# A change to a kernel

A Trainium2 kernel in raw Bass. Each change is traced through the code before it is run; then its result is given, and at the end why.

## The inputs

From the reference program:

~~~python
D_MODEL = 1024
BATCH = 1
SEQ = 256
DEPTH = 1
LRU_HEADS = 8
LRU_WIDTH = D_MODEL // 2
LRU_HEAD_DIM = LRU_WIDTH // LRU_HEADS
LRU_CONV = 4
LRU_C = 8.0
ATTN_HEADS = 8
ATTN_WIDTH = D_MODEL // 2
HEAD_DIM = ATTN_WIDTH // ATTN_HEADS
MIX_WIDTH = LRU_WIDTH + ATTN_WIDTH
IN_WIDTH = 2 * LRU_WIDTH + 3 * ATTN_WIDTH
MOBA_BLOCK = 256
MOBA_TOPK = 3
Q_CHUNK = 32
D_FF = 2816
FFN_CONV = 3
EPS = 1e-6
kernel_name = 'hybrid_rglru_moba_convffn'
_drawn_inputs = setup_inputs
def setup_inputs(seed: int = 0) -> dict:
    key = jax.random.key(seed)
    ks = jax.random.split(key, 24)
    f32 = jnp.float32
    def nrm(k, shape, scale):
        return jax.random.normal(k, shape, f32) * scale
    def gain(k, n):
        return 1.0 + 0.05 * jax.random.normal(k, (DEPTH, n), f32)
    u = jax.random.uniform(ks[11], (DEPTH, LRU_WIDTH), f32, 0.9, 0.999)
    a_base = u ** (1.0 / LRU_C)
    return {
        'x': nrm(ks[0], (BATCH, SEQ, D_MODEL), 1.0),
        'mix_norm_g': gain(ks[1], D_MODEL),
        'w_in': nrm(ks[2], (DEPTH, D_MODEL, IN_WIDTH), D_MODEL ** -0.5),
        'lru_conv_w': nrm(ks[3], (DEPTH, LRU_CONV, LRU_WIDTH), LRU_CONV ** -0.5),
        'lru_conv_b': nrm(ks[4], (DEPTH, LRU_WIDTH), 0.02),
        'lru_w_a': nrm(ks[5], (DEPTH, LRU_HEADS, LRU_HEAD_DIM, LRU_HEAD_DIM), LRU_HEAD_DIM ** -0.5),
        'lru_b_a': nrm(ks[6], (DEPTH, LRU_WIDTH), 0.02),
        'lru_w_i': nrm(ks[7], (DEPTH, LRU_HEADS, LRU_HEAD_DIM, LRU_HEAD_DIM), LRU_HEAD_DIM ** -0.5),
        'lru_b_i': nrm(ks[8], (DEPTH, LRU_WIDTH), 0.02),
        'lru_lambda': jnp.log(a_base) - jnp.log1p(-a_base),
        'q_norm_g': gain(ks[9], HEAD_DIM),
        'k_norm_g': gain(ks[10], HEAD_DIM),
        'lru_out_g': gain(ks[12], LRU_WIDTH),
        'attn_out_g': gain(ks[13], ATTN_WIDTH),
        'w_out': nrm(ks[14], (DEPTH, MIX_WIDTH, D_MODEL), MIX_WIDTH ** -0.5),
        'ffn_norm_g': gain(ks[15], D_MODEL),
        'w_up': nrm(ks[16], (DEPTH, D_MODEL, 2 * D_FF), D_MODEL ** -0.5),
        'ffn_conv_w': nrm(ks[17], (DEPTH, FFN_CONV, 2 * D_FF), FFN_CONV ** -0.5),
        'ffn_conv_b': nrm(ks[18], (DEPTH, 2 * D_FF), 0.02),
        'w_down': nrm(ks[19], (DEPTH, D_FF, D_MODEL), D_FF ** -0.5),
    }
def setup_inputs(seed=0):
    import zlib
    import numpy as np
    out = dict(_drawn_inputs(seed))
    spreads = {}
    factors = {'lru_b_a': 21.553, 'lru_b_i': 8.0, 'ffn_conv_b': 4.836}
    for name, (base, spread) in spreads.items():
        noise = np.random.default_rng([zlib.crc32(name.encode()), seed]).standard_normal(out[name].shape)
        drawn = base * np.exp(spread * noise) if base else spread * noise
        out[name] = jnp.asarray(drawn.astype(out[name].dtype))
    for name, factor in factors.items():
        out[name] = (out[name] * factor).astype(out[name].dtype)
    return out
~~~

## The kernel

This version passes the check below. Parts that the changes do not touch are left out, as marked.

~~~python
from contextlib import ExitStack
import concourse.bass as bass
from concourse import mybir
F32 = mybir.dt.float32
F32R = mybir.dt.float32r
ACT = mybir.ActivationFunctionType
ALU = mybir.AluOpType
AX_X = mybir.AxisListType.X
P = 128
HALF = P // 2
D_MODEL = 1024
SEQ = 256
LRU_WIDTH = 512
LRU_HEADS = 8
LRU_HEAD_DIM = LRU_WIDTH // LRU_HEADS
LRU_CONV = 4
LRU_C = 8.0
ATTN_WIDTH = 512
HEADS = 8
HEAD_DIM = ATTN_WIDTH // HEADS
D_FF = 2816
FFN_CONV = 3
EPS = 1e-6
KC = D_MODEL // P
TT = SEQ // P
LC = LRU_WIDTH // P
STEPS = D_FF // P
UNIT = 1024
RAW = 6
RING = 6
WARM_UP = 11
F_CUT = 384
POOL_HEADS = 4
MASKED = -3.0e38
KEYS = [P, 2 * P]
KEY_AT = [0, P]
SCORES = sum(KEYS)
U_Q, U_K, U_X, U_Y, U_V, U_O = 0, 4, 8, 12, 16, 20
VECTOR_HI = (1, 0, 2, 17, 18, 20, 21, 19, 22, 31)
VECTOR_AHEAD = (20, 21, 22, 31)
U_FFN = 28
U_SPARE = U_FFN + 2
LOOP_STEPS = 4
PASSES = (STEPS - 2) // LOOP_STEPS
LOOP_UNITS = 3 * LOOP_STEPS
LAG = 2
PEELED = LAG + LOOP_STEPS
U_LAST = U_FFN + 3 * STEPS - 1
UNITS = U_LAST + 1
DMAS = UNITS // 2
assert LRU_WIDTH == ATTN_WIDTH
assert (STEPS - 2) % LOOP_STEPS == 0 and LOOP_UNITS % RING == 0 and LOOP_UNITS == 2 * RAW and UNITS % 2 == 0
def up_units(s):
    at = U_FFN + max(3 * s - 1, 0)
    return at, at + 1
def down_unit(s):
    return U_LAST if s == STEPS - 1 else U_FFN + 3 * s + 4
CONSUMED = list(range(U_FFN))
# ... lines 59 to 61 left out
USED = {u: n + 1 for n, u in enumerate(CONSUMED)}
assert sorted(USED) == list(range(UNITS))
HI_ORDER = ((0, 2), (0, 3), (1, 0), (1, 1), (1, 2), (1, 3), (0, 4), (0, 5), (1, 4), (1, 5),
            (0, 6), (0, 7), (1, 6), (1, 7))
LO_ORDER = ((0, 2), (0, 3), (1, 0), (1, 1), (1, 2), (1, 3), (0, 4), (1, 4), (0, 5), (1, 5),
            (0, 6), (1, 6), (0, 7), (1, 7))
LO_UNITS = (1, 0)
MIX_G, CONV_W, CONV_B, B_A, B_I, LAMBDA = 0, 8, 24, 28, 32, 36
LRU_G, ATTN_G, FFN_G, Q_G, K_G = 40, 44, 48, 56, 57
FFN_W, FFN_B = 58, 58 + FFN_CONV * 2 * STEPS
N_PAR = FFN_B + 2 * STEPS
def build_layer(nc, x, stream, params, gates, out):
    with ExitStack() as ctx:
        def sb(name, shape, dt=F32):
            return ctx.enter_context(nc.sbuf_tensor(name, shape, dt))
        def sem(name):
            return ctx.enter_context(nc.semaphore(name))
        bank = [ctx.enter_context(nc.psum_tensor(f"bank{b}", [P, 512], F32)) for b in range(8)]
# ... lines 80 to 92 left out
        ygate = sb("ygate", [P, LC, SEQ])
# ... lines 94 to 107 left out
        def flat(t):
            return t[:, :, :].rearrange("p c t -> p (c t)")
        prob_home = (*((flat(qk_tok), SCORES * j) for j in range(5)),
                     (flat(v_tok), 0), (flat(p_T), 7 * SCORES), (flat(v_tok), SCORES))
        probs = [tile[:, at:at + SCORES] for tile, at in prob_home]
# ... lines 113 to 146 left out
        hi_done, lo_done, unit_used = sem("hi_done"), sem("lo_done"), sem("unit_used")
# ... lines 148 to 156 left out
        gates_done, gates_read = sem("gates_done"), sem("gates_read")
# ... lines 158 to 167 left out
        scores, shifted, probs_done = sem("scores"), sem("shifted"), sem("probs_done")
# ... lines 169 to 178 left out
        tap_g, tap_v, prod_done, act_hi_done = sem("tap_g"), sem("tap_v"), sem("prod_done"), sem("act_hi_done")
        cross_out, joined_g, joined_v = sem("cross_out"), sem("joined_g"), sem("joined_v")
        chain = sem("chain")
        pool_chain = sem("pool_chain")
        down_done, final = sem("down_done"), sem("final")
        last_added = sem("last_added")
        def raw_unit(u):
            return raw[(u // 2) % RAW][:, UNIT * (u % 2):UNIT * (u % 2 + 1)]
        def hi_tile(u):
            return w_spare if u == U_SPARE else w_hi[u % RING]
        def by_chunk(tile):
            return tile[:, :].rearrange("p (kc n) -> p kc n", kc=KC)
        def up_bank(s, which):
            return bank[(0, 1, 6, 7)[2 * (s % 2) + which]]
        Q_ACC, K_ACC, X_ACC = bank[0:2], bank[2:4], bank[4:8]
        Y_ACC, V_ACC = bank[2:4], bank[4:6]
        QK_T = bank[0:4]
        S_BANK, P_BANK = (*bank[0:4], *bank[0:2], *bank[4:6]), (*bank[6:8], *bank[0:2])
        OUT_SUM, A_ACC = bank[5][:, 0:2 * TT], (bank[4], bank[2])
        Y_PIECES = ((0, slice(0, 512), bank[0][:, 0:512]), (0, slice(512, 1024), bank[1][:, 0:512]),
                    (1, slice(0, 512), bank[6][:, 0:512]), (1, slice(512, 1024), bank[7][:, 0:512]))
        A_PIECES = ((0, slice(0, 512), bank[2][:, 0:512]), (0, slice(512, 1024), bank[3][:, 0:512]),
                    (1, slice(0, 512), bank[4][:, 0:512]), (1, slice(512, 768), bank[5][:, 0:256]),
                    (1, slice(768, 1024), bank[7][:, 0:256]))
        DOWN = (bank[4], bank[5], bank[2], bank[3])
        END_PIECES = ((0, slice(0, 512), DOWN[0][:, 0:512]), (0, slice(512, 1024), DOWN[1][:, 0:512]),
                      (1, slice(0, 512), DOWN[2][:, 0:512]), (1, slice(512, 768), DOWN[3][:, 0:256]),
                      (1, slice(768, 1024), bank[1][:, 0:256]))
        def hi_count(u):
            return u + 1 - sum(v <= u for v in VECTOR_HI)
        def lo_count(u):
            return LO_UNITS.index(u) + 1 if u in LO_UNITS else u + 1
        def x_at(m, kc):
            tile, at = (bank[2 + kc % 4], kc // 4) if m == 0 else (bank[6 + kc // 4], kc % 4)
            return tile[:, P * at:P * (at + 1)]
        GATE_ORDER = (0, 2, 1, 3)
        def gate_acc(g, c):
            at = SEQ * (1 - c // 2)
            return X_ACC[2 * (c % 2) + g][:, at:at + SEQ]
        def f_at(m, kc):
            return bank[((2, 3, 6, 4), (2, 3, 4, 5))[m][kc % 4]][:, P * (kc // 4):P * (kc // 4 + 1)]
        def a_at(c):
            return A_ACC[c // 2][:, SEQ * (c % 2):SEQ * (c % 2 + 1)]
        def slope(h):
            return 2.0 ** (-8.0 * (h + 1) / HEADS)
        def at_pass(it, per, value):
            return value if it is None else it * per + value
        block = ctx.enter_context(nc.Block())
        @block.sync
        def _(sp):
            x_t = x[0].rearrange("(m p) d -> m p d", p=P)
            sp.dma_start(x_tok[:, 0, :], x_t[0]).then_inc(x_landed[0], 16)
            sp.dma_start(raw[0][:, :], stream[0]).then_inc(raw_landed[0], 16)
            sp.dma_start(x_tok[:, 1, :], x_t[1]).then_inc(x_landed[1], 16)
            sp.dma_start(par[:, :], params).then_inc(par_landed, 16)
            for n in range(1, RAW):
                sp.dma_start(raw[n][:, :], stream[n]).then_inc(raw_landed[n], 16)
            sp.wait_ge(unit_used, 2)
            def reload(n, units_split):
                sp.wait_ge(lo_done, units_split)
                if isinstance(n, int):
                    src = stream[n]
                else:
                    src = stream[bass.ds(n, 1)].rearrange("one p c -> (one p) c")
                return src
# ... lines 244 to 256 left out
        def _(pool):
# ... lines 258 to 273 left out
            pool.dma_start(w_gate.rearrange("p g c j -> p (g c j)"), gates).then_inc(gates_landed, 16)
            pool.wait_ge(dist_done, 1 + HEADS)
            for h in range(POOL_HEADS):
                pool.wait_ge(row_rec_done, h // 2 + 1)
                for m in range(TT):
                    part = probs[h][:, KEY_AT[m]:KEY_AT[m] + KEYS[m]]
                    pool.tensor_scalar(part, part, row_rec[:, h, m:m + 1], None, ALU.mult).then_inc(probs_scaled, 1)
        @block.scalar
        def _(act):
            def hi(u, it=None):
                act.wait_ge(raw_landed[(u // 2) % RAW], at_pass(it, 16, 16 * (u // 2 // RAW + 1)))
                if u >= RING and u != U_SPARE:
                    act.wait_ge(unit_used, at_pass(it, LOOP_UNITS, USED[u - RING]))
                act.activation(hi_tile(u)[:, :], raw_unit(u), ACT.Copy).then_inc(hi_done, 1)
            def his(*units):
                for u in units:
                    hi(u)
            act.wait_ge(consts, 1)
            act.activation(warm_out, eps, ACT.Sqrt).then_inc(warm, 1)
            def x_square(m, cols):
                act.wait_ge(x_landed[m], 16)
                act.activation(flat(ygate)[:, cols], x_tok[:, m, cols], ACT.Square,
                               accum_out=x_ss[:, m:m + 1]).then_inc(x_sq, 1)
            def x_root(m, bias):
                act.wait_ge(x_sq, m + 1)
                act.activation(x_rms[:, m:m + 1], x_ss[:, m:m + 1], ACT.Sqrt, bias=bias,
                               scale=1.0 / D_MODEL).then_inc(x_rms_done, 1)
            def x_scale(m):
                act.wait_ge(x_rec, m + 1)
                act.activation(x_norm[m][:, 0:F_CUT], x_tok[:, m, 0:F_CUT], ACT.Copy,
                               scale=x_rstd[:, m:m + 1]).then_inc(x_normed[m], 1)
            def x_ready(m, kc):
                act.wait_ge(xT[m], kc % 4 + 1 if m == 0 else kc // 4 + 1)
            def plain(kc):
                x_ready(0, kc)
                act.activation(h_plain[:, kc, 0:P], x_at(0, kc), ACT.Copy,
                               scale=mix_g[:, kc:kc + 1]).then_inc(plain_done, 1)
            def h_part(m, kc):
                x_ready(m, kc)
                if m == 0 and kc >= 6:
                    act.wait_ge(hT_lo, LO_ORDER.index((0, kc - 4)) + 1)
                act.activation(h_hi[:, kc, P * m:P * (m + 1)], x_at(m, kc), ACT.Copy,
                               scale=mix_g[:, kc:kc + 1]).then_inc(hT_hi, 1)
            def plain_hi(kc):
                act.wait_ge(plain_done, 2)
                act.activation(h_hi[:, kc, 0:P], h_plain[:, kc, 0:P], ACT.Copy).then_inc(hT_hi, 1)
# ... lines 320 to 337 left out
            act.wait_ge(par_landed, 16)
            def squares(g, acc, last_unit):
                act.wait_ge(unit_used, last_unit + 1)
                if g >= 1:
                    act.wait_ge(qk_sum, g)
                act.activation(sq_tok, acc[:, :], ACT.Square).then_inc(qk_sq, 1)
            def roots(g):
                act.wait_ge(qk_sum, g + TT)
                act.activation(qk_rms[:, g:g + TT, :], qk_ss[:, g:g + TT, :], ACT.Sqrt, bias=eps,
                               scale=1.0 / HEAD_DIM).then_inc(qk_rms_done, 1)
            def conv_first(c):
                act.wait_ge(unit_used, U_X + c + 1)
                w3 = CONV_W + (LRU_CONV - 1) * LC + c
                act.activation(xc[:, c, :], X_ACC[c][:, 0:SEQ], ACT.Identity, bias=par[:, CONV_B + c:CONV_B + c + 1],
                               scale=par[:, w3:w3 + 1]).then_inc(conv_base, 1)
            def exps(h):
                act.wait_ge(shifted, h + 1)
                for m in range(TT):
                    part = slice(KEY_AT[m], KEY_AT[m] + KEYS[m])
                    act.activation(probs[h][:, part], probs[h][:, part], ACT.Exp, scale=-1.0,
                                   bias=neg_max[:, h, m:m + 1],
                                   accum_out=row_sum[:, h, m:m + 1]).then_inc(probs_done, 1)
            def p_out(h):
                act.wait_ge(pT, h + 1)
                act.activation(p_T[:, h, :], P_BANK[h % 4][:, 0:SCORES], ACT.Copy).then_inc(pT_read, 1)
            squares(0, Q_ACC[0], U_K - 1)
            squares(1, Q_ACC[1], U_K - 1)
# ... lines 365 to 389 left out
            for n, c in enumerate(GATE_ORDER):
                act.wait_ge(gates_done, 2 * (n // 2) + 2)
                act.activation(gate_r[:, c, :], gate_acc(0, c), ACT.Sigmoid, bias=par[:, B_A + c:B_A + c + 1])
                for rows, swapped in ((slice(0, HALF), slice(HALF, P)), (slice(HALF, P), slice(0, HALF))):
                    ins = act.activation(gate_i[rows, c, :], gate_acc(1, c)[swapped, :], ACT.Sigmoid,
                                         bias=par[rows, B_I + c:B_I + c + 1])
                ins.then_inc(gates_read, 1)
            act.wait_ge(log_c_done, 1)
            act.wait_ge(gates_read, LC)
            for c in range(LC):
                act.activation(decay[:, c, :], gate_r[:, c, :], ACT.Exp, scale=log_c[:, c:c + 1])
                act.activation(tanh_a[:, c, :], gate_r[:, c, :], ACT.Tanh,
                               scale=log_c[:, c:c + 1]).then_inc(decay_done, 1)
                p_out(c)
            act.wait_ge(decay_done, LC)
            act.activation(flat(gate_r), flat(decay), ACT.Square).then_inc(a2_done, 1)
            for h in range(4, HEADS):
                exps(h)
            act.wait_ge(one_m_a2, 1)
            act.activation(flat(tanh_a), flat(tanh_a), ACT.Sqrt, scale=-1.0).then_inc(root_done, 1)
            for j in range(2):
                act.wait_ge(unit_used, U_Y + 2 * j + 2)
                act.activation(ygate[:, 2 * j:2 * j + 2, :], Y_ACC[j][:, :].rearrange("p (c t) -> p c t", c=2),
                               ACT.Gelu_apprx_tanh).then_inc(ygate_done, 1)
            for h in range(4, HEADS):
                p_out(h)
            def y_to_hi(c):
                act.activation(mix_hi[:, c, :], ygate[:, c, :], ACT.Copy,
                               scale=par[:, LRU_G + c:LRU_G + c + 1]).then_inc(y_hi, 1)
            def v_out(m):
                if m == 0:
                    act.wait_ge(v_half, 1)
                else:
                    act.wait_ge(unit_used, U_O)
                act.activation(v_tok[:, m, :], V_ACC[m][:, :], ACT.Copy).then_inc(v_ready, 1)
            v_out(0)
            v_out(1)
            act.wait_ge(y_done, 1)
            y_to_hi(0)
            y_to_hi(1)
            act.activation(y_sq, flat(ygate), ACT.Square).then_inc(y_sq_done, 1)
            y_to_hi(2)
            y_to_hi(3)
# ... lines 433 to 443 left out
            def f_square(i):
                m, cols, _ = A_PIECES[i]
                act.wait_ge(x2_done, i + 1)
                if i:
                    act.wait_ge(f_sq, i)
                act.activation(sq_tok[:, 0:cols.stop - cols.start], x_tok[:, m, cols], ACT.Square,
                               accum_out=f_ss[:, i:i + 1]).then_inc(f_sq, 1)
            def f_norm(m):
                last = (1, len(A_PIECES) - 1)[m]
                act.wait_ge(f_added, (1, 3)[m])
                act.wait_ge(f_sq, last + 1)
                act.activation(f_rms[:, m:m + 1], f_ss[:, last:last + 1], ACT.Sqrt, bias=f_sum[:, m:m + 1],
                               scale=1.0 / D_MODEL).then_inc(f_rms_done, 1)
                act.wait_ge(f_rec, m + 1)
                act.activation(x_norm[m][:, 0:F_CUT], x_tok[:, m, 0:F_CUT], ACT.Copy,
                               scale=f_rstd[:, m:m + 1]).then_inc(f_normed, 1)
            def f_part(m, kc):
                tok = slice(P * m, P * (m + 1))
                act.wait_ge(fT, 4 * m + kc % 4 + 1)
                if kc >= 4:
                    act.wait_ge(fT_lo, KC * m + kc - 4 + 1)
                act.activation(h_hi[:, kc, tok], f_at(m, kc), ACT.Copy,
                               scale=par[:, FFN_G + kc:FFN_G + kc + 1]).then_inc(fT_hi, 1)
# ... lines 467 to 478 left out
            def ffn_cross(s, which, it=None):
                act.wait_ge(unit_used, at_pass(it, LOOP_UNITS, USED[up_units(s)[which]]))
                act.activation(cross[which][s % 2], up_bank(s, which)[:, SEQ:2 * SEQ], ACT.Copy).then_inc(cross_out, 1)
            def ffn_base(s, which, it=None):
                act.wait_ge((joined_g, joined_v)[which], at_pass(it, LOOP_STEPS, s + 1))
                if s >= 2:
                    act.wait_ge(prod_done, at_pass(it, LOOP_STEPS, s - 1))
                col = at_pass(it, LOOP_STEPS, s + which * STEPS)
                act.activation((conv_g, conv_v)[which][s % 2], joined[which][s % 2], ACT.Identity,
                               bias=par[:, bass.ds(col + FFN_B, 1)],
                               scale=par[:, bass.ds(col + (FFN_W + 4 * STEPS), 1)]).then_inc(up_base, 1)
            def ffn_gelu(s, it=None):
                act.wait_ge(conv_g_done, at_pass(it, LOOP_STEPS, s + 1))
                act.activation(gelu_g[s % 2], conv_g[s % 2], ACT.Gelu_apprx_tanh).then_inc(gelu_done, 1)
            def ffn_act_hi(s, it=None):
                act.wait_ge(prod_done, at_pass(it, LOOP_STEPS, s + 1))
                if s >= 2:
                    act.wait_ge(unit_used, at_pass(it, LOOP_UNITS, USED[down_unit(s - 2)]))
                act.activation(act_hi[:, s % 2, :], prod[s % 2], ACT.Copy).then_inc(act_hi_done, 1)
            def ffn_step(t, it=None):
                g, v = up_units(t)
                if t > LAG:
                    hi(down_unit(t - LAG), it)
                    hi(g, it)
                ffn_cross(t - 1, 0, it)
                hi(v, it)
                ffn_cross(t - 1, 1, it)
                ffn_base(t - 1, 0, it)
                ffn_act_hi(t - 2, it)
                ffn_base(t - 1, 1, it)
                ffn_gelu(t - 1, it)
# ... lines 510 to 531 left out
        def _(dve):
            links = [0]
            def link(ins):
                links[0] += 1
                ins.then_inc(chain, 1)
                dve.wait_ge(chain, links[0])
            def hi(u):
                dve.wait_ge(raw_landed[(u // 2) % RAW], 16 * (u // 2 // RAW + 1))
                if u >= RING:
                    dve.wait_ge(unit_used, u - RING + 1)
                dve.tensor_copy(w_hi[u % RING][:, :], raw_unit(u)).then_inc(own_hi, 1)
            def lo(u, it=None):
                if u in VECTOR_HI:
                    if u >= RING and u not in VECTOR_AHEAD:
                        hi(u)
                    dve.wait_ge(own_hi, VECTOR_HI.index(u) + 1)
                else:
                    dve.wait_ge(hi_done, at_pass(it, LOOP_UNITS, hi_count(u)))
                if u == U_SPARE:
                    dve.wait_ge(unit_used, USED[u - RING])
                dve.tensor_tensor(w_lo[u % RING][:, :], raw_unit(u), hi_tile(u)[:, :].bitcast(F32),
                                  ALU.subtract).then_inc(lo_done, 1)
            def los(*units):
                for u in units:
                    lo(u)
            def x_reciprocal(m):
                dve.wait_ge(x_rms_done, m + 1)
                dve.reciprocal(x_rstd[:, m:m + 1], x_rms[:, m:m + 1]).then_inc(x_rec, 1)
            def x_scale(m):
                dve.wait_ge(x_rec, m + 1)
                dve.tensor_scalar(x_norm[m][:, F_CUT:D_MODEL], x_tok[:, m, F_CUT:D_MODEL], x_rstd[:, m:m + 1], None,
                                  ALU.mult).then_inc(x_normed[m], 1)
            def x_square(m):
                dve.wait_ge(x_landed[m], 16)
                half = x_tok[:, m, 0:512]
                link(dve.tensor_tensor_reduce(flat(tanh_a)[:, 0:512], half, half, 1.0, 0.0, ALU.mult,
                                              ALU.add, x_part))
                dve.tensor_scalar(x_mean, x_part, 1.0 / D_MODEL, EPS, ALU.mult, ALU.add).then_inc(x_mean_done, 1)
            def h_part(m, kc):
                done = HI_ORDER.index((m, kc)) + 1
                dve.wait_ge(hT_hi, done if m == 0 else HI_ORDER.index((1, 4 * (kc // 4) + 3)) + 1)
                tok = slice(P * m, P * (m + 1))
                dve.scalar_tensor_tensor(h_lo[:, kc, tok], x_at(m, kc), mix_g[:, kc:kc + 1],
                                         h_hi[:, kc, tok].bitcast(F32), ALU.mult, ALU.subtract).then_inc(hT_lo, 1)
            def plain_lo(kc):
                dve.wait_ge(hT_hi, len(HI_ORDER) + kc + 1)
                dve.tensor_tensor(h_lo[:, kc, 0:P], h_plain[:, kc, 0:P], h_hi[:, kc, 0:P].bitcast(F32),
                                  ALU.subtract).then_inc(hT_lo, 1)
# ... lines 580 to 601 left out
            plain_lo(1)
            dve.wait_ge(dist_done, 1 + HEADS)
            dve.wait_ge(par_landed, 16)
            dve.tensor_scalar(q_scale, q_scale, par[:, Q_G:Q_G + 1], None, ALU.mult).then_inc(q_scale_done, 1)
            los(4, 5, 6, 7, 8)
            def head_sums(g):
                dve.wait_ge(qk_sq, g + 1)
                dve.tensor_reduce(qk_ss[:, g, :], sq_tok.rearrange("p (h d) -> p h d", h=HEADS), AX_X,
                                  ALU.add).then_inc(qk_sum, 1)
            def head_norms(g, acc):
                dve.wait_ge(qk_rms_done, g // TT + 1)
                link(dve.reciprocal(qk_rstd[:, g:g + TT, :], qk_rms[:, g:g + TT, :]))
                for m in range(TT):
                    dve.tensor_tensor(qk_tok[:, g + m, :].rearrange("p (h d) -> p h d", h=HEADS),
                                      acc[m][:, :].rearrange("p (h d) -> p h d", h=HEADS),
                                      qk_rstd[:, g + m, :].unsqueeze(2).to_broadcast([P, HEADS, HEAD_DIM]),
                                      ALU.mult).then_inc(qk_norm, 1)
            def conv_rest(c):
                dve.wait_ge(conv_base, c + 1)
                for back in range(1, LRU_CONV):
                    col = CONV_W + (LRU_CONV - 1 - back) * LC + c
                    tap = dve.scalar_tensor_tensor(xc[:, c, back:SEQ], X_ACC[c][:, 0:SEQ - back],
                                                   par[:, col:col + 1], xc[:, c, back:SEQ], ALU.mult, ALU.add)
                    if back < LRU_CONV - 1:
                        link(tap)
                tap.then_inc(conv_done, 1)
            def shift(h):
                dve.wait_ge(scores, h + 1)
                if h == 0:
                    dve.wait_ge(dist_done, 1)
                for m in range(TT):
                    part = slice(KEY_AT[m], KEY_AT[m] + KEYS[m])
                    ins = dve.tensor_tensor_reduce(probs[h][:, part], S_BANK[h][:, part],
                                                   neg_dist[:, 2 * P - KEYS[m]:2 * P], -slope(h), 3.4e38, ALU.add,
                                                   ALU.min, neg_max[:, h, m:m + 1])
                ins.then_inc(shifted, 1)
            def row_reciprocals(h):
                dve.wait_ge(probs_done, TT * (h + 2))
                dve.reciprocal(row_rec[:, h:h + 2, :], row_sum[:, h:h + 2, :]).then_inc(row_rec_done, 1)
            def row_scale(h):
                dve.wait_ge(probs_done, TT * (h + 1))
                link(dve.reciprocal(row_rec[:, h, :], row_sum[:, h, :]))
                for m in range(TT):
                    part = probs[h][:, KEY_AT[m]:KEY_AT[m] + KEYS[m]]
                    dve.tensor_scalar(part, part, row_rec[:, h, m:m + 1], None, ALU.mult).then_inc(vector_scaled, 1)
            head_sums(0)
            head_sums(1)
            head_norms(0, Q_ACC)
# ... lines 650 to 681 left out
            shift(7)
            dve.wait_ge(gates_read, LC)
            dve.wait_ge(conv_done, LC)
            dve.tensor_tensor(flat(gate_i), flat(gate_i), flat(xc), ALU.mult).then_inc(lru_in, 1)
# ... lines 686 to 704 left out
            dve.wait_ge(scan_done, LC)
            dve.tensor_tensor(flat(ygate), flat(tanh_a), flat(ygate), ALU.mult).then_inc(y_done, 1)
            los(20)
            def y_to_lo(c):
                dve.wait_ge(y_hi, c + 1)
                dve.scalar_tensor_tensor(mix_lo[:, c, :], ygate[:, c, :], par[:, LRU_G + c:LRU_G + c + 1],
                                         mix_hi[:, c, :].bitcast(F32), ALU.mult, ALU.subtract).then_inc(mix_ready, 1)
            def chunk_sums(pairs, sums, sq, done):
                link(dve.tensor_tensor(pairs, sq[:, 0:512], sq[:, 512:1024], ALU.add))
                dve.tensor_tensor(sums, pairs[:, 0:SEQ], pairs[:, SEQ:2 * SEQ], ALU.add).then_inc(done, 1)
# ... lines 715 to 725 left out
            for c in range(LC):
                dve.wait_ge(a_hi, 2 if c < 2 else LC)
                dve.scalar_tensor_tensor(mix_lo[:, LC + c, :], a_at(c), par[:, ATTN_G + c:ATTN_G + c + 1],
                                         mix_hi[:, LC + c, :].bitcast(F32), ALU.mult, ALU.subtract).then_inc(mix_ready, 1)
# ... lines 730 to 733 left out
            def y_add(i):
                m, cols, acc = Y_PIECES[i]
                if i == len(Y_PIECES) - 1:
                    dve.wait_ge(unit_used, U_O + LC)
                else:
                    dve.wait_ge(wy_done, i + 1)
                dve.scalar_tensor_tensor(x_tok[:, m, cols], acc, y_rstd[:, m:m + 1], x_tok[:, m, cols],
                                         ALU.mult, ALU.add).then_inc(y_added, 1)
# ... lines 742 to 745 left out
            def f_add(i):
                m, cols, acc = A_PIECES[i]
                if i == len(A_PIECES) - 1:
                    dve.wait_ge(unit_used, U_FFN)
                else:
                    dve.wait_ge(wout_done, i + 1)
                dve.scalar_tensor_tensor(x_tok[:, m, cols], acc, a_rstd[:, m:m + 1], x_tok[:, m, cols],
                                         ALU.mult, ALU.add).then_inc(x2_done, 1)
            def f_mean(i):
                m = A_PIECES[i][0]
                dve.wait_ge(f_sq, i + 1)
                if i in (0, 2):
                    dve.tensor_scalar(f_sum[:, m:m + 1], f_ss[:, i:i + 1], 1.0 / D_MODEL, EPS, ALU.mult,
                                      ALU.add).then_inc(f_added, 1)
                else:
                    dve.wait_ge(f_added, 2)
                    dve.scalar_tensor_tensor(f_sum[:, m:m + 1], f_ss[:, i:i + 1], 1.0 / D_MODEL, f_sum[:, m:m + 1],
                                             ALU.mult, ALU.add).then_inc(f_added, 1)
            def f_norm(m):
                dve.wait_ge(f_rms_done, m + 1)
                dve.reciprocal(f_rstd[:, m:m + 1], f_rms[:, m:m + 1]).then_inc(f_rec, 1)
                dve.wait_ge(f_rec, m + 1)
                dve.tensor_scalar(x_norm[m][:, F_CUT:D_MODEL], x_tok[:, m, F_CUT:D_MODEL], f_rstd[:, m:m + 1], None,
                                  ALU.mult).then_inc(f_normed, 1)
            def f_part(m, kc):
                tok = slice(P * m, P * (m + 1))
                dve.wait_ge(fT_hi, KC * m + kc + 1)
                dve.scalar_tensor_tensor(h_lo[:, kc, tok], f_at(m, kc), par[:, FFN_G + kc:FFN_G + kc + 1],
                                         h_hi[:, kc, tok].bitcast(F32), ALU.mult, ALU.subtract).then_inc(fT_lo, 1)
# ... lines 775 to 792 left out
            def ffn_join(s, which, it=None):
                dve.wait_ge(cross_out, at_pass(it, 2 * LOOP_STEPS, 2 * s + which + 1))
                dve.tensor_tensor(joined[which][s % 2], up_bank(s, which)[:, 0:SEQ], cross[which][s % 2],
                                  ALU.add).then_inc((joined_g, joined_v)[which], 1)
            def ffn_taps(s, which, tapped, done, it=None):
                dve.wait_ge(up_base, at_pass(it, 2 * LOOP_STEPS, 2 * s + which + 1))
                acc, col = (conv_g, conv_v)[which][s % 2], at_pass(it, LOOP_STEPS, s + which * STEPS)
                dve.scalar_tensor_tensor(acc[:, 1:SEQ], joined[which][s % 2][:, 0:SEQ - 1],
                                         par[:, bass.ds(col + (FFN_W + 2 * STEPS), 1)], acc[:, 1:SEQ],
                                         ALU.mult, ALU.add).then_inc(tapped, 1)
                dve.wait_ge(tapped, at_pass(it, LOOP_STEPS, s + 1))
                dve.scalar_tensor_tensor(acc[:, 2:SEQ], joined[which][s % 2][:, 0:SEQ - 2],
                                         par[:, bass.ds(col + FFN_W, 1)], acc[:, 2:SEQ],
                                         ALU.mult, ALU.add).then_inc(done, 1)
            def ffn_prod(s, it=None):
                count = at_pass(it, LOOP_STEPS, s + 1)
                dve.wait_ge(gelu_done, count)
                dve.wait_ge(conv_v_done, count)
                dve.tensor_tensor(prod[s % 2], gelu_g[s % 2], conv_v[s % 2], ALU.mult).then_inc(prod_done, 1)
            def ffn_act_lo(s, it=None):
                dve.wait_ge(act_hi_done, at_pass(it, LOOP_STEPS, s + 1))
                dve.tensor_tensor(act_lo[:, s % 2, :], prod[s % 2], act_hi[:, s % 2, :].bitcast(F32),
                                  ALU.subtract).then_inc(act_ready, 1)
            def ffn_step(t, it=None):
                g, v = up_units(t)
                if t > LAG:
                    lo(down_unit(t - LAG), it)
                    lo(g, it)
                ffn_join(t - 1, 0, it)
                lo(v, it)
                ffn_join(t - 1, 1, it)
                ffn_taps(t - 1, 0, tap_g, conv_g_done, it)
                ffn_act_lo(t - 2, it)
                ffn_taps(t - 1, 1, tap_v, conv_v_done, it)
                ffn_prod(t - 1, it)
# ... lines 828 to 847 left out
            ffn_act_lo(STEPS - 1)
            dve.wait_ge(unit_used, USED[down_unit(STEPS - 3)])
            last = x_tok[:, TT - 1, 768:1024]
            dve.tensor_tensor(last, last, DOWN[3][:, 256:512], ALU.add).then_inc(last_added, 1)
            for i, (m, cols, acc) in enumerate(END_PIECES):
                dve.wait_ge(down_done, i + 1)
                if i == len(END_PIECES) - 1:
                    dve.wait_ge(last_added, 1)
                dve.tensor_tensor(x_tok[:, m, cols], x_tok[:, m, cols], acc, ALU.add).then_inc(final, 1)
        @block.tensor
        def _(pe):
            def three(acc, lhs_hi, lhs_lo, rhs_hi, rhs_lo, first, last, lo_ready=None, resumed=False):
                pe.matmul(acc, lhs_hi, rhs_hi, start=first, stop=False, skip_group_check=resumed)
                pe.matmul(acc, lhs_hi, rhs_lo, start=False, stop=False, skip_group_check=resumed)
                if lo_ready is not None:
                    pe.wait_ge(*lo_ready)
                return pe.matmul(acc, lhs_lo, rhs_hi, start=False, stop=last, skip_group_check=resumed)
            def split(u, it=None):
                pe.wait_ge(lo_done, at_pass(it, LOOP_UNITS, lo_count(u)))
            def cols_unit(u, acc, it=None, h_ready=None):
                split(u, it)
                whi, wlo = by_chunk(w_hi[u % RING]), by_chunk(w_lo[u % RING])
                for kc in range(KC):
                    if h_ready is not None:
                        pe.wait_ge(h_ready, KC + kc + 1)
                    ins = three(acc, whi[:, kc, :], wlo[:, kc, :], h_hi[:, kc, :], h_lo[:, kc, :],
                                kc == 0, kc == KC - 1)
                ins.then_inc(unit_used, 1)
            def rows_product(u, kc, m, banks):
                cols, tok = slice(512 * (kc % 2), 512 * (kc % 2 + 1)), slice(P * m, P * (m + 1))
                return three(banks[m][:, :], h_hi[:, kc, tok], h_lo[:, kc, tok],
                             w_hi[u % RING][:, cols], w_lo[u % RING][:, cols], kc == 0, kc == KC - 1)
            def first_product(m, kc):
                u, cols, tok = kc // 2, slice(512 * (kc % 2), 512 * (kc % 2 + 1)), slice(P * m, P * (m + 1))
                pe.wait_ge(own_hi, VECTOR_HI.index(u) + 1)
                pe.wait_ge(hT_hi, HI_ORDER.index((m, kc)) + 1)
                pe.matmul(Q_ACC[m][:, :], h_hi[:, kc, tok], w_hi[u][:, cols], start=False, stop=False)
                split(u)
                pe.matmul(Q_ACC[m][:, :], h_hi[:, kc, tok], w_lo[u][:, cols], start=False, stop=False)
                pe.wait_ge(hT_lo, LO_ORDER.index((m, kc)) + 1)
                return pe.matmul(Q_ACC[m][:, :], h_lo[:, kc, tok], w_hi[u][:, cols], start=False, stop=False)
            def rows_unit(u, first_unit, banks):
                split(u)
                for kc in (2 * (u - first_unit), 2 * (u - first_unit) + 1):
                    for m in range(TT):
                        ins = rows_product(u, kc, m, banks)
                ins.then_inc(unit_used, 1)
            def q_plain(kc):
                pe.wait_ge(raw_landed[0], 16)
                pe.wait_ge(plain_done, kc + 1)
                return pe.matmul(Q_ACC[0][:, :], h_plain[:, kc, 0:P],
                                 raw_unit(0)[:, 512 * kc:512 * (kc + 1)], start=kc == 0, stop=False)
            def q_part(m, kc, h_part, w_part, first=False, last=False):
                cols, tok, at = slice(512 * (kc % 2), 512 * (kc % 2 + 1)), slice(P * m, P * (m + 1)), kc // 2
                return pe.matmul(Q_ACC[m][:, :], h_part[:, kc, tok], w_part[at][:, cols], start=first, stop=last)
# ... lines 903 to 918 left out
            def down_like(u, banks, m, n, lhs_hi, lhs_lo, first, last, lo_ready):
                tok = slice(P * m, P * (m + 1))
                return three(banks[2 * m + n][:, :], lhs_hi[:, tok], lhs_lo[:, tok],
                             w_hi[u % RING][:, 512 * n:512 * (n + 1)], w_lo[u % RING][:, 512 * n:512 * (n + 1)],
                             first, last, lo_ready, 2 * m + n == 3)
            def warm_up(products, tile):
                for _ in range(products):
                    pe.matmul(tile[:, 0:P], ones[:, :], ones[:, :], start=True, stop=True)
# ... lines 927 to 929 left out
            def transpose_x(m):
                pe.wait_ge(x_normed[m], 2)
                for group in (((0, 4), (1, 5), (2, 6), (3, 7)), (range(0, 4), range(4, 8)))[m]:
                    for kc in group:
                        ins = pe.transpose(x_at(m, kc), x_norm[m][:, P * kc:P * (kc + 1)], ident[:, :])
                    ins.then_inc(xT[m], 1)
            transpose_x(0)
            q_plain(0)
            q_plain(1)
            first_product(0, 2)
            first_product(0, 3)
            transpose_x(1)
            q_by_kind(((1, 0), (1, 1), (1, 2), (1, 3))).then_inc(unit_used, 2)
            for u in (2, 3):
                q_by_kind(((0, 2 * u), (0, 2 * u + 1), (1, 2 * u), (1, 2 * u + 1))).then_inc(unit_used, 1)
            pe.wait_ge(hT_lo, len(LO_ORDER) + 2)
            def transpose_qk(c):
                for g in range(2 * TT):
                    ins = pe.transpose(QK_T[c][:, P * g:P * (g + 1)], qk_tok[:, g, P * c:P * (c + 1)], ident[:, :])
                ins.then_inc(qkT, 1)
            def score_part(h, m):
                c, rows_h = h // 2, slice(HEAD_DIM * (h % 2), HEAD_DIM * (h % 2 + 1))
                return pe.matmul(S_BANK[h][:, KEY_AT[m]:KEY_AT[m] + KEYS[m]],
                                 q_T[rows_h, c, P * m:P * (m + 1)], k_T[rows_h, c, 0:KEYS[m]],
                                 start=True, stop=True)
            def score_pair(h):
                if h == 0:
                    pe.wait_ge(qkT_read, LC)
                elif h == 4:
                    pe.wait_ge(shifted, 2)
                elif h == 6:
                    pe.wait_ge(gates_read, 2)
                for m in range(TT):
                    for j in range(2):
                        ins = score_part(h + j, m)
                        if m == TT - 1:
                            ins.then_inc(scores, 1)
            def transpose_p(h):
                if h < POOL_HEADS:
                    pe.wait_ge(probs_scaled, TT * (h + 1))
                else:
                    pe.wait_ge(vector_scaled, TT * (h - POOL_HEADS + 1))
                if h == 0:
                    pe.wait_ge(gates_read, LC)
                if h == 2:
                    pe.wait_ge(shifted, 6)
                if h >= 4:
                    pe.wait_ge(pT_read, h - 3)
                for b in range(SCORES // P):
                    ins = pe.transpose(P_BANK[h % 4][:, P * b:P * (b + 1)], probs[h][:, P * b:P * (b + 1)],
                                       ident[:, :])
                ins.then_inc(pT, 1)
            def gates_product(c):
                pe.wait_ge(conv_done, LC)
                even, odd = slice(0, HALF), slice(HALF, P)
                for g, rows, cols in ((0, even, even), (1, odd, even), (1, even, odd), (0, odd, odd)):
                    ins = pe.matmul(gate_acc(g, c)[cols, :], w_gate[rows, g, c, rows], xc[rows, c, :], start=True,
                                    stop=True)
                ins.then_inc(gates_done, 1)
            def y_unit(c):
                cols_unit(U_Y + c, Y_ACC[c // 2][:, SEQ * (c % 2):SEQ * (c % 2 + 1)])
            pe.wait_ge(hi_done, hi_count(U_K))
            for kc in range(2):
                for m in range(TT):
                    cols, tok = slice(512 * kc, 512 * (kc + 1)), slice(P * m, P * (m + 1))
                    pe.matmul(K_ACC[m][:, :], h_hi[:, kc, tok], w_hi[U_K][:, cols], start=kc == 0, stop=False)
            split(U_K)
            for kc in range(2):
                for m in range(TT):
                    cols, tok = slice(512 * kc, 512 * (kc + 1)), slice(P * m, P * (m + 1))
                    pe.matmul(K_ACC[m][:, :], h_hi[:, kc, tok], w_lo[U_K][:, cols], start=False, stop=False)
                    ins = pe.matmul(K_ACC[m][:, :], h_lo[:, kc, tok], w_hi[U_K][:, cols], start=False, stop=False)
            ins.then_inc(unit_used, 1)
            for j in range(1, 4):
                rows_unit(U_K + j, U_K, K_ACC)
            cols_unit(U_X, X_ACC[0][:, 0:SEQ])
            cols_unit(U_X + 1, X_ACC[1][:, 0:SEQ])
            pe.wait_ge(qk_norm, 2 * TT)
            for c in range(LC):
                transpose_qk(c)
            cols_unit(U_X + 2, X_ACC[2][:, 0:SEQ])
            score_pair(0)
            score_pair(2)
            cols_unit(U_X + 3, X_ACC[3][:, 0:SEQ])
            pe.wait_ge(shifted, 4)
            y_unit(0)
            pe.wait_ge(gates_landed, 16)
            for c in GATE_ORDER:
                gates_product(c)
            y_unit(1)
            score_pair(4)
            score_pair(6)
            y_unit(2)
            for h in range(4):
                transpose_p(h)
            y_unit(3)
            pe.wait_ge(shifted, HEADS)
            rows_unit(U_V, U_V, V_ACC)
            rows_unit(U_V + 1, U_V, V_ACC)
            for h in range(4, HEADS):
                transpose_p(h)
            rows_unit(U_V + 2, U_V, V_ACC)
            split(U_V + 3)
            for m in range(TT):
                for k in range(2):
                    kc, cols, tok = KC - 2 + k, slice(512 * k, 512 * (k + 1)), slice(P * m, P * (m + 1))
                    at = (U_V + 3) % RING
                    ins = three(V_ACC[m][:, :], h_hi[:, kc, tok], h_lo[:, kc, tok],
                                w_hi[at][:, cols], w_lo[at][:, cols], False, k == 1)
                ins.then_inc((v_half, unit_used)[m], 1)
            def out_sums():
                pe.wait_ge(y_chunks, 1)
                pe.wait_ge(a_chunks, 1)
                for n, squares in enumerate((y_sq_sum, a_sq_sum)):
                    for m in range(TT):
                        ins = pe.matmul(OUT_SUM[:, TT * n + m:TT * n + m + 1], squares[:, P * m:P * (m + 1)],
                                        ones[:, 0:1], start=True, stop=True)
                ins.then_inc(out_sum, 1)
            def out_piece(u, piece, first, last):
                kc, (m, cols, acc) = u - U_O, piece
                tok = slice(P * m, P * (m + 1))
                pe.wait_ge(mix_ready, kc + 1)
                return three(acc, mix_hi[:, kc, tok], mix_lo[:, kc, tok], w_hi[u % RING][:, cols],
                             w_lo[u % RING][:, cols], kc == first, kc == last)
            def y_piece(u, i):
                return out_piece(u, Y_PIECES[i], 0, LC - 1)
            def a_piece(u, i):
                return out_piece(u, A_PIECES[i], LC, KC - 1)
            def attend(h, m):
                half, v_head = slice(HEAD_DIM * (h % 2), HEAD_DIM * (h % 2 + 1)), slice(HEAD_DIM * h, HEAD_DIM * (h + 1))
                queries, at = slice(P * m, SEQ), KEY_AT[m] if m == 0 else 2 * P
                return pe.matmul(a_at(h // 2)[half, queries], v_tok[:, m, v_head], p_T[:, h, at:at + SEQ - P * m],
                                 start=m == 0 and h // 2 % 2 == 0, stop=m == TT - 1, skip_group_check=True)
            pe.wait_ge(pT_read, HEADS)
            pe.wait_ge(v_ready, 1)
            for h in range(HEADS):
                attend(h, 0)
            pe.wait_ge(v_ready, TT)
            for h in range(HEADS):
                ins = attend(h, 1)
                if h % 4 == 3:
                    ins.then_inc(o_done, 1)
            pe.wait_ge(shifted, HEADS)
            for j in range(LC):
                if j == LC - 1:
# ... lines 1075 to 1077 left out
                for i in range(len(Y_PIECES)):
                    ins = y_piece(u, i)
                    if j == LC - 1 and i < len(Y_PIECES) - 1:
                        ins.then_inc(wy_done, 1)
                ins.then_inc(unit_used, 1)
            pe.wait_ge(mix_ready, KC)
            pe.wait_ge(out_rms_done, 1)
            def transpose_f(m):
                pe.wait_ge(f_normed, 2 * m + 2)
                for group in ((0, 4), (1, 5), (2, 6), (3, 7)):
                    if group == (3, 7):
                        pe.wait_ge(x2_done, 3 if m == 0 else 4)
                    for k in group:
                        ins = pe.transpose(f_at(m, k), x_norm[m][:, P * k:P * (k + 1)], ident[:, :])
                    ins.then_inc(fT, 1)
# ... lines 1093 to 1098 left out
            for i in range(2, len(A_PIECES)):
                for j in range(LC, KC):
# ... lines 1101 to 1103 left out
                    if i == len(A_PIECES) - 1:
                        ins.then_inc(unit_used, 1)
                if i < len(A_PIECES) - 1:
                    ins.then_inc(wout_done, 1)
# ... lines 1108 to 1115 left out
                def high(kc):
                    pe.wait_ge(fT_lo, KC * m + kc + 1)
                    pe.matmul(out, whi[:, kc, :], h_both[:, kc, :, tok], start=m == 0 and kc == 0, stop=False,
                              skip_group_check=True)
                return high
            def early_low(s, which):
                u = up_units(s)[which]
                wlo, acc = by_chunk(w_lo[u % RING]), up_bank(s, which)
                split(u)
                for kc in range(KC):
                    ins = pe.matmul(acc[:, 0:SEQ], wlo[:, kc, :], h_hi[:, kc, :], start=False, stop=kc == KC - 1,
                                    skip_group_check=True)
                ins.then_inc(unit_used, 1)
            gate0, value0 = early_high(0, 0, 0), early_high(0, 1, 0)
            for chunks in (range(6), (6, 7)):
# ... lines 1131 to 1152 left out
            def ffn_up(s, it=None):
                for which, u in enumerate(up_units(s)):
# ... lines 1155 to 1162 left out
                    for kc in range(KC):
                        ins = pe.matmul(acc[:, 0:SEQ], wlo[:, kc, :], h_hi[:, kc, :], start=False, stop=kc == KC - 1)
                    ins.then_inc(unit_used, 1)
            def ffn_down(s, it=None):
                u = down_unit(s)
                split(u, it)
                pe.wait_ge(act_ready, at_pass(it, LOOP_STEPS, s + 1))
                for m in range(TT):
                    for n in range(2):
                        ins = down_like(u, DOWN, m, n, act_hi[:, s % 2, :], act_lo[:, s % 2, :],
                                        s == 0, 2 * m + n == 3, None)
                ins.then_inc(unit_used, 1)
            def ffn_end():
                def product(i, s, first=False):
                    m, cols, acc = END_PIECES[i]
                    tok, u = slice(P * m, P * (m + 1)), down_unit(s)
                    return three(acc, act_hi[:, s % 2, tok], act_lo[:, s % 2, tok], w_hi[u % RING][:, cols],
                                 w_lo[u % RING][:, cols], first, s == STEPS - 1,
                                 (act_ready, STEPS) if s == STEPS - 1 else None, i == 3)
# ... lines 1182 to 1203 left out
    def by_channels(w, col, width, n):
        part = w[:, col:col + width].reshape(KC, P, n, P)
        return part.transpose(2, 1, 0, 3).reshape(n, P, UNIT)
    def by_rows(w, n):
        per = UNIT // w.shape[1]
        return w.reshape(n, per, P, w.shape[1]).transpose(0, 2, 1, 3).reshape(n, P, UNIT)
# ... lines 1210 to 1217 left out
    units = np.concatenate([
        by_rows(w_in[:, 1024:1536], 4),
        by_rows(w_in[:, 1536:2048], 4),
        by_channels(w_in, 0, LRU_WIDTH, LC),
        by_channels(w_in, LRU_WIDTH, LRU_WIDTH, LC),
        by_rows(w_in[:, 2048:2560], 4),
# ... lines 1224 to 1237 left out
def kernel(**inputs):
# ... lines 1239 to 1244 left out
    for name, a in lay_out({k: _np.asarray(a) for k, a in inputs.items()}, _np).items():
        a = _np.ascontiguousarray(a)
        arrays[f"in_{name}_dram"] = a
        args.append(nc.dram_tensor(f"in_{name}_dram", a.shape, _mybir.dt.from_np(a.dtype), kind="ExternalInput").ap())
    args.append(nc.dram_tensor("out_0_dram", (1, SEQ, D_MODEL), _mybir.dt.float32, kind="ExternalOutput").ap())
# ... lines 1250 to 1253 left out
~~~

## The check

Each version is built for the chip and then run in the instruction-level simulator with its race detector on. The run must end, and the outputs must be finite and agree with the reference within bounds. A version can fail by a data race, a semaphore race, a deadlock, NaN or inf, wrong values, a read of memory that it has not written, or a refusal by the build. The simulator fills memory that was never written with NaN and refuses most reads of bytes that still belong to an earlier tile.

## Change 1, to the kernel above

~~~diff
--- before.py
+++ after.py
@@ -191,9 +191,11 @@
         def up_bank(s, which):
             return bank[(0, 1, 6, 7)[2 * (s % 2) + which]]
         Q_ACC, K_ACC, X_ACC = bank[0:2], bank[2:4], bank[4:8]
-        Y_ACC, V_ACC = bank[2:4], bank[4:6]
+        Y_ACC = (bank[2][:, 0:SEQ], bank[4][:, 0:SEQ], bank[4][:, SEQ:2 * SEQ], bank[2][:, SEQ:2 * SEQ])
+        Y_PAIRS = ((slice(1, 3), bank[4], U_Y + 3), (slice(0, 4, 3), bank[2], U_Y + 4))
+        V_ACC = (bank[5], bank[3])
         QK_T = bank[0:4]
-        S_BANK, P_BANK = (*bank[0:4], *bank[0:2], *bank[4:6]), (*bank[6:8], *bank[0:2])
+        P_BANK = (*bank[6:8], *bank[0:2])
         OUT_SUM, A_ACC = bank[5][:, 0:2 * TT], (bank[4], bank[2])
         Y_PIECES = ((0, slice(0, 512), bank[0][:, 0:512]), (0, slice(512, 1024), bank[1][:, 0:512]),
                     (1, slice(0, 512), bank[6][:, 0:512]), (1, slice(512, 1024), bank[7][:, 0:512]))
@@ -217,6 +219,12 @@
             return X_ACC[2 * (c % 2) + g][:, at:at + SEQ]
         def f_at(m, kc):
             return bank[((2, 3, 6, 4), (2, 3, 4, 5))[m][kc % 4]][:, P * (kc // 4):P * (kc // 4 + 1)]
+        def s_at(h, m):
+            at = KEY_AT[m]
+            if h == 7:
+                at = (SCORES, SEQ)[m]
+            s_bank = bank[h % 4] if h < 6 else (bank[3] if h == 6 else bank[1 + m])
+            return s_bank[:, at:at + KEYS[m]]
         def a_at(c):
             return A_ACC[c // 2][:, SEQ * (c % 2):SEQ * (c % 2 + 1)]
         def slope(h):
@@ -408,8 +416,9 @@
             act.wait_ge(one_m_a2, 1)
             act.activation(flat(tanh_a), flat(tanh_a), ACT.Sqrt, scale=-1.0).then_inc(root_done, 1)
             for j in range(2):
-                act.wait_ge(unit_used, U_Y + 2 * j + 2)
-                act.activation(ygate[:, 2 * j:2 * j + 2, :], Y_ACC[j][:, :].rearrange("p (c t) -> p c t", c=2),
+                chunks, acc, units = Y_PAIRS[j]
+                act.wait_ge(unit_used, units)
+                act.activation(ygate[:, chunks, :], acc[:, :].rearrange("p (c t) -> p c t", c=2),
                                ACT.Gelu_apprx_tanh).then_inc(ygate_done, 1)
             for h in range(4, HEADS):
                 p_out(h)
@@ -631,7 +640,7 @@
                     dve.wait_ge(dist_done, 1)
                 for m in range(TT):
                     part = slice(KEY_AT[m], KEY_AT[m] + KEYS[m])
-                    ins = dve.tensor_tensor_reduce(probs[h][:, part], S_BANK[h][:, part],
+                    ins = dve.tensor_tensor_reduce(probs[h][:, part], s_at(h, m),
                                                    neg_dist[:, 2 * P - KEYS[m]:2 * P], -slope(h), 3.4e38, ALU.add,
                                                    ALU.min, neg_max[:, h, m:m + 1])
                 ins.then_inc(shifted, 1)
@@ -949,7 +958,7 @@
                 ins.then_inc(qkT, 1)
             def score_part(h, m):
                 c, rows_h = h // 2, slice(HEAD_DIM * (h % 2), HEAD_DIM * (h % 2 + 1))
-                return pe.matmul(S_BANK[h][:, KEY_AT[m]:KEY_AT[m] + KEYS[m]],
+                return pe.matmul(s_at(h, m),
                                  q_T[rows_h, c, P * m:P * (m + 1)], k_T[rows_h, c, 0:KEYS[m]],
                                  start=True, stop=True)
             def score_pair(h):
@@ -958,7 +967,7 @@
                 elif h == 4:
                     pe.wait_ge(shifted, 2)
                 elif h == 6:
-                    pe.wait_ge(gates_read, 2)
+                    pe.wait_ge(shifted, 4)
                 for m in range(TT):
                     for j in range(2):
                         ins = score_part(h + j, m)
@@ -972,7 +981,9 @@
                 if h == 0:
                     pe.wait_ge(gates_read, LC)
                 if h == 2:
-                    pe.wait_ge(shifted, 6)
+                    pe.wait_ge(shifted, 5)
+                if h == 3:
+                    pe.wait_ge(shifted, HEADS)
                 if h >= 4:
                     pe.wait_ge(pT_read, h - 3)
                 for b in range(SCORES // P):
@@ -987,7 +998,7 @@
                                     stop=True)
                 ins.then_inc(gates_done, 1)
             def y_unit(c):
-                cols_unit(U_Y + c, Y_ACC[c // 2][:, SEQ * (c % 2):SEQ * (c % 2 + 1)])
+                cols_unit(U_Y + c, Y_ACC[c])
             pe.wait_ge(hi_done, hi_count(U_K))
             for kc in range(2):
                 for m in range(TT):
@@ -1016,9 +1027,10 @@
             pe.wait_ge(gates_landed, 16)
             for c in GATE_ORDER:
                 gates_product(c)
-            y_unit(1)
             score_pair(4)
             score_pair(6)
+            pe.wait_ge(gates_read, 2)
+            y_unit(1)
             y_unit(2)
             for h in range(4):
                 transpose_p(h)
~~~

### Trace

1. The diff, hunk by hunk.
- `Y_ACC` becomes four slices: Y0 bank2[0:256], Y1 bank4[0:256], Y2 bank4[256:512], Y3 bank2[256:512]. `Y_PAIRS` is new. `V_ACC` moves to banks 5 and 3. `S_BANK` goes.
- `s_at(h, m)` gives the score slices.
- The two Gelu activations use `Y_PAIRS`: bank, chunks, `unit_used` count.
- `shift` and `score_part` use `s_at`.
- `score_pair(6)` waits `shifted` 4 instead of `gates_read` 2.
- `transpose_p(2)` waits `shifted` 5 instead of 6, and `transpose_p(3)` waits `shifted` 8.
- `y_unit` uses `Y_ACC[c]`.
- PE order: gates, scores 4 to 7, wait `gates_read` 2, then Y1 and Y2.

2. Score slices, by hand. KEYS are 128 and 256, KEY_AT 0 and 128, SCORES 384. Heads 0 to 3 use banks 0 to 3, columns 0:384. Head 4 uses bank 0 and head 5 bank 1, columns 0:384. Head 6 uses bank 3, columns 0:384. Head 7 has m=0 in bank1[384:512] and m=1 in bank2[256:512]. Each slice is within one 2 KiB bank, and its width matches `probs[h][:, part]` and `neg_dist`. Shapes are legal, with one PSUM tensor input per Vector instruction.

3. Do Y1 and Y2 overwrite unread gates? `gate_acc(g, c)` puts c=0 in banks 4 and 5 columns 256:512, c=2 in the same banks columns 0:256, and c=1, 3 in banks 6 and 7. GATE_ORDER is (0, 2, 1, 3), so `gates_read` 2 means c=0 and c=2 were read. `pe.wait_ge(gates_read, 2)` precedes `y_unit(1)`, and both new Y slices in bank 4 are free. The wait closes it.

4. Do the `start=True` products damage a neighbour? Y0 finishes in bank2[0:256]. Head 7, m=1, then clears the bank's written bits and writes columns 256:512. The Trainium skill's PSUM page says that only bits are cleared, not data; Y0 needs no more accumulation. Y3 later starts over columns 256:512, but `transpose_p(3)` waits `shifted` 8 before it, so head 7 has been read. Y1 is complete before Y2 starts in bank 4. Values are preserved.

5. Gelu counts. For j=0, bank 4 holds chunks 1 and 2, `slice(1, 3)`, and the wait is U_Y + 3 = 15, reached when unit 14 (Y2) completes. For j=1, bank 2 holds Y0 and Y3, `slice(0, 4, 3)` is chunks 0 and 3, and the wait is 16, unit 15. Both chunk orders agree with the columns, and no PE product writes either bank between the count and the read: V uses banks 5 and 3, the transposes use 6, 7, 0 and 1. The final product by `y_done` takes the whole `flat(ygate)`. Intermediate lines 686 to 704 are left out.

6. V and later users. Bank 5's gates c=0, 2 were read before Y1. Bank 3 held head 6, read at `shifted` 8, ahead of V. `v_out(m)` reads V_ACC[m] after `v_half` or `unit_used` 20. `attend(h, 1)` and the later pieces in banks 3 and 5 follow `pe.wait_ge(v_ready, TT)`. Bank 4 for `attend` was last read by Gelu j=0; PE waits `pT_read` 8, whose last four increments come from ScalarE instructions after the Gelus. ScalarE's queue is strict FIFO by the same skill page. This closes.

7. P_BANK reuse. Heads 0 and 1 transpose into banks 6 and 7 after `gates_read` 4. Head 2 takes bank 0, where head 4's scores lay, and `shifted` 5 covers shift(4). Head 3 takes bank 1, holding heads 5 and 7 m=0, and `shifted` 8 covers both.

8. Can the new order stall? Scores 4 and 5 need `shifted` 2, scores 6 and 7 need 4, already passed before Y0. Y1 then needs two sigmoid groups, which need `gates_done` 2, and PE has issued those products. Units 17 to 22 are converted by VectorE; hi(19) needs `unit_used` 14, which Y1 gives. Even if that wait precedes shift(4), nothing before Y1 needs more than `shifted` 4. Lines 365 to 389 and 650 to 681 are left out, but no printed wait forms a cycle.

9. Is bank 1 free when head 7 writes it? PE order is `score_pair(4)`, with (4,0), (5,0), (4,1), (5,1), then `score_pair(6)`, with (6,0), (7,0), (6,1), (7,1). Product (5,1) raises `scores` to 6, and that lets VectorE run shift(5), which reads bank1[0:128] and bank1[128:384]. The next PE wait is `pe.wait_ge(shifted, 4)`, already satisfied by the wait before `y_unit(0)`. Hence product (7,0) writes bank1[384:512] with no order against shift(5). It would need `shifted` 6.

10. Do disjoint columns rescue it? The skill's PSUM page says that a TensorE write and a VectorE read in one bank and quadrant collide whether the bytes are the same or disjoint, and it requires guarding by bank and quadrant. Both accesses cover all 128 partitions. The other direction does not order them either: shift(5) waits `scores` 6, while (7,0) comes after that increment and the next one, `scores` 7, comes after (7,0). The PE product will often finish during shift(4), but no semaphore forces that.

11. Is there another such pair? Head 6 in bank 3 and head 7 m=1 in bank 2 face only shift(3) and shift(2), covered by `shifted` 4. Scores 4 and 5 in banks 0 and 1 are covered by `shifted` 2. Reads of bank1[384:512] by shift(7) meet no PE write before `shifted` 8. The bank 1 pair is the only one found. The surrounding code keeps the bank rule: the sigmoids wait for both gate products of a bank, and `A_PIECES` and `END_PIECES` put the last 256 columns in a separate bank.

12. Weighing. Values, counts, Gelu pairing and progress hold. The fault is the write of head 7's first score part into bank 1 while shift(5) may be reading it, present on every build as an unordered pair, though actual overlap depends on timing. The forecast is a PSUM bank conflict reported as a data race; what remains for a pass is a detector that looks only at overlapping bytes or actual simultaneity.

Verdict before the run: it fails with a data race (chance of passing: 29 in 100).

### Result

The version failed with a data race.

~~~text
PsumBankConflict: PSUM bank conflict (core 0): DVE READ(bank1) and the earlier PE WRITE(bank1) both use PSUM bank 1, partitions 0-31, and nothing orders them: the earlier instruction is PE instruction #285 and engine DVE is only synchronized with PE instructions through #283.
Prior Instruction I-2027 :  PE Matmult out=[dt.float32@bank1_set+384:[[512, 128], [1, 128]]] in=[dt.float32@k_T_set+66304:[[1024, 64], [1, 128]], dt.float32@q_T_set+66304:[[1024, 64], [1, 128]]] start_tensor_calc=True stop_tensor_calc=True tile_size=(64, 128) tile_position=(64, 0) 
Current Instruction I-1073 : DVE TENSOR_TENSOR_REDUCE_ADD_MIN wait:S[scores]>=6 out=[dt.float32@v_tok_set:[[1024, 128], [1, 128]], dt.float32@small_set+54:[[208, 128], [1, 1]]] in=[dt.float32@bank1_set:[[512, 128], [1, 128]], dt.float32@neg_dist_set+128:[[256, 128], [1, 128]], 340000000000000000000000000000000000000, -0.015625] isa_opcode=174 verify=True op_name=TENSOR_TENSOR_REDUCE_ADD_MIN rd1_en=True subdim=0 shape=CustomDveShape.TTSS imm2=0.0 row=2 perf_max=0 stateful=False 
~~~

## Trying a fix

Step 9 found it: PE #285 is product (7, 0) at `bank1_set+384`, and `shift(5)`, waiting `scores` 6, orders only #283. The changed `shifted` 4 wait stops short of that reader. The repair must supply `shifted` 6 before `score_pair(6)`; no other placement changes.

~~~diff
--- before.py
+++ after.py
@@ -968,5 +968,5 @@
                     pe.wait_ge(shifted, 2)
                 elif h == 6:
-                    pe.wait_ge(shifted, 4)
+                    pe.wait_ge(shifted, 6)
                 for m in range(TT):
                     for j in range(2):
~~~

Count 6 follows both parts of `shift(5)`, so bank 1 is unread when (7, 0) writes it, and slices and values stay. The new risk is a stall in left-out Vector lines, such as `hi(19)` awaiting Y1 before `shift(5)`. The message speaks against it: had `unit_used` 14 been awaited there, DVE would be synchronized beyond #285. A hidden later fault in the moved Y or V banks remains possible, but the printed waits cover those banks. Chance of passing: 87 in 100.

The patched version passed the check.

The run confirms that the wait for `shifted` 6 orders the reported pair and does not stall; the patched version was not run on a chip. The patch cures the fault and keeps the change's placement. It gives up overlap of `score_pair(6)` with shift(4) and shift(5), holding back (6,0) too, whose bank 3 did not need it; a wait just before (7,0) would order the reported pair and hold back less, so the try's "must supply `shifted` 6 before `score_pair(6)`" asks for the wait one product earlier than the pair needs.

## Why change 1 failed

The rule comes from the Trainium skill's PSUM page: two engines must not use one bank and quadrant unordered, even at disjoint columns. Before the change `S_BANK` gave heads 6 and 7 banks 4 and 5, so no later head's scores went into bank 1 after head 5's.

A run on a chip would be harmed if the two overlapped: the same page records `PSUM_COLLISION` and wrong data for colliding reads. Overlap on a chip was not run.

The trace in hindsight. The forecast was right. Steps 9 and 10 decided it, and both hold on the missing order; the checker's report at disjoint columns ends the doubt left in step 12. Step 9's "It would need `shifted` 6" is the order that the patched version supplies. Step 8 shows progress only for a wait of 4. With 6, a wait for Y1 ahead of shift(5) would stall, and the patched version ran to the end. Steps 5 and 8 leave lines 686 to 704, 365 to 389 and 650 to 681 unseen; the patched version, which shares them, passed. The timing remark in step 10, that the product "will often finish during shift(4)", is a guess that no run shows.

To carry over. When a change packs another product into spare columns of a PSUM bank, check that the other engine's reader of the old columns waits for the new write, or the new write for that reader: order is owed per bank and quadrant, and a count raised by the last product into the old columns does not cover a later product.
